# Modulated transformer block: gated mixing, attention, feed-forward, convolution, and expert lookup

A Trainium2 kernel in raw Bass, and a series of changes to it. Each change is traced through the code, then its result is given.

The kernel drives each engine by hand: `Engine.did` counts an engine's finished instructions on its semaphore and returns a mark, and `Engine.wait` makes another engine wait for such a mark. Weights stream through ring slots and are split into a high and a low float32r part; `rows_of` and `toks_of` multiply them in three passes into a PSUM bank from `bank()`, and a `use` callback evacuates the bank and returns the mark kept in `p.free`. 4 is kept in form Background generators (`gate_norm`, `pick`, `attending`) are stepped between projection tiles through `beside[0]`, so that their VectorE, ScalarE and TensorE work is issued among the matmuls. Each attention runs score, softmax with maximum, transpose and weighted sum as a three-stage pipeline over 16 pairs of token block and head, and writes its result to `XH` and `XL`.

## The inputs

The reference program's inputs, by name, type and shape:

~~~text
x: float32 [1, 256, 1024]
c: float32 [1, 1024]
ctx: float32 [1, 256, 1024]
c_ctx: float32 [1024]
w_mod: float32 [2, 1024, 6144]
b_mod: float32 [2, 6144]
norm_g: float32 [2, 2, 1024]
w_in: float32 [1, 1024, 2560]
w_out: float32 [1, 1024, 1024]
ln_v_g: float32 [1, 512]
w_sp: float32 [1, 4, 128, 128]
b_sp: float32 [1, 4, 128]
rpb: float32 [1, 8, 15, 31]
w_pw1: float32 [1, 1024, 2048]
b_pw1: float32 [1, 2048]
w_dw: float32 [1, 31, 1024]
b_dw: float32 [1, 1024]
ln_c_g: float32 [1, 1024]
ln_c_b: float32 [1, 1024]
w_pw2: float32 [1, 1024, 1024]
b_pw2: float32 [1, 1024]
w_ff1: float32 [2, 1024, 4096]
w_ff2: float32 [2, 4096, 1024]
final_g: float32 [1024]
c_2: float32 [1, 1024]
w_ada_2: float32 [1, 1024, 6144]
b_ada_2: float32 [1, 6144]
norm_attn_2: float32 [1, 1024]
norm_ffn_2: float32 [1, 1024]
w_in_2: float32 [1, 1024, 3396]
w_out_2: float32 [1, 1024, 1024]
rel_bias_2: float32 [16, 32]
peer_wq_2: float32 [1, 1024, 2048]
peer_subkeys_2: float32 [1, 8, 2, 128, 128]
peer_u_2: float32 [1, 16384, 1024]
peer_v_2: float32 [1, 16384, 1024]
norm_final_2: float32 [1024]
~~~

## The kernel

This version passes the check below. Parts that the changes do not touch are left out, as marked.

~~~python
from contextlib import ExitStack
import concourse.bass as bass
from concourse import mybir
F32 = mybir.dt.float32
F32R = mybir.dt.float32r
U32 = mybir.dt.uint32
ALU = mybir.AluOpType
ACT = mybir.ActivationFunctionType
AX = mybir.AxisListType
NEG = -1e30
GONE = -3e38
EPS = 1e-6
SLOTS, MSLOTS = 4, 2
SPLITS = 3
COLS = [("c", 8), ("cc", 8), ("c2", 8), ("bm0", 48), ("bm1", 48), ("bm2", 48), ("ng", 32), ("lng", 4),
        ("bpw1", 16), ("wdw", 248), ("bdw", 8), ("lcg", 8), ("lcb", 8), ("bpw2", 8), ("na", 8), ("nf", 8), ("fg", 8)]
class Engine:
    def __init__(self, name, eng, sem):
        self.name, self.eng, self.sem, self.n, self.seen = name, eng, sem, 0, {}
    def wait(self, *marks):
        for m in marks:
            if m is None:
                continue
            if isinstance(m, list):
                self.wait(*m)
                continue
            key, sem, v = m
            if self.seen.get(key, 0) < v:
                self.eng.wait_ge(sem, v)
                self.seen[key] = v
    def did(self, ins):
        self.n += 1
        ins.then_inc(self.sem, 1)
        return (self.name, self.sem, self.n)
class Place:
    def __init__(self, ap, name=None, sem=None):
        self.ap, self.name, self.sem, self.n, self.free, self.here, self.read, self.full = ap, name, sem, 0, [], None, [], None
class Rota:
    def __init__(self, places):
        self.places, self.at = places, -1
    def next(self):
        self.at = (self.at + 1) % len(self.places)
        return self.places[self.at]
def program(nc, A, out):
    ctx = ExitStack()
    with ctx:
        def sb(name, shape, dt=F32):
            return ctx.enter_context(nc.sbuf_tensor(name, shape, dt))
        def sem(name):
            return ctx.enter_context(nc.semaphore(name))
        PE = Engine("pe", nc.tensor, sem("s_pe"))
        V = Engine("v", nc.vector, sem("s_v"))
        S = Engine("s", nc.scalar, sem("s_s"))
        G = Engine("g", nc.gpsimd, sem("s_g"))
        SP = Engine("sp", nc.sync, None)
        te, ve, se, ge = nc.tensor, nc.vector, nc.scalar, nc.gpsimd
        xT = sb("xT", [128, 8, 256])
        cT = sb("cT", [128, 8, 256])
        sq = sb("sq", [128, 8, 256])
        HID = sb("HID", [128, 7168])
        bias = sb("bias", [128, 4096])
        acc = sb("acc", [128, 2, 1024])
        P2 = sb("P2", [128, 2, 512])
        PT2 = sb("PT2", [128, 2, 512])
        On = sb("On", [128, 512])
        ncol = sum(n for _, n in COLS)
        cols = sb("cols", [128, ncol])
        bsp = sb("bsp", [128, 512])
        wsp = sb("wsp", [128, 512])
        ident = sb("ident", [128, 128])
        onesn = sb("onesn", [128, 128])
        ones = sb("ones", [128, 128])
        sc3 = sb("sc3", [128, 4, 8])
        M = sb("M", [128, 4, 48])
        ab = sb("ab", [128, 6, 8])
        rr = sb("rr", [128, 2, 256])
        sums = sb("sums", [128, 64])
        g2row = sb("g2row", [128, 1024])
        identr = sb("identr", [128, 128], F32R)
        early = ctx.enter_context(ExitStack())
        def esb(name, shape, dt=F32):
            return early.enter_context(nc.sbuf_tensor(name, shape, dt))
        ring = sb("ring", [128, SLOTS + MSLOTS, 2048])
        hH, hL = esb("hH", [128, 8, 256], F32R), esb("hL", [128, 8, 256], F32R)
        XB = esb("XB", [128, 4096], F32R)
        XH = XB[:, 0:2048].rearrange("p (k t) -> p k t", k=8)
        XL = XB[:, 2048:4096].rearrange("p (k t) -> p k t", k=8)
        WB = esb("WB", [128, SPLITS, 2, 1024], F32R)
        def f(ap):
            return ap.bitcast(F32)
# ... lines 91 to 94 left out
        banks = [ctx.enter_context(nc.psum_tensor(f"ps{i}", [128, 512], F32)) for i in range(8)]
        B8 = [Place(b) for b in banks]
        psum6, psum4 = Rota(B8[:6]), Rota(B8[:4])
        use4 = [False]
        def bank():
            return (psum4 if use4[0] else psum6).next()
        OB = B8[6:]
        slots = [Place(ring[:, i, :], f"slot{i}", sem(f"s_slot{i}")) for i in range(SLOTS + MSLOTS)]
        slots, mslots = Rota(slots[:SLOTS]), Rota(slots[SLOTS:])
        n_once = [0]
        def once(dst, src, eng=SP, *marks):
            n_once[0] += 1
            s = sem(f"s_once{n_once[0]}")
            eng.wait(*marks)
            eng.eng.dma_start(dst, src).then_inc(s, 16)
            return (f"once{n_once[0]}", s, 16)
        def load(src, ring=slots):
            p = ring.next()
            SP.wait(*p.free)
            assert p.n == 0 or p.free
            p.n += 16
            nc.sync.dma_start(p.ap, src).then_inc(p.sem, 16)
            p.here = (p.name, p.sem, p.n)
            p.free = []
            return p
        m_cols = once(cols[:], A["cols"])
        m_x = once(xT[:], A["xT"], S)
        g0 = G.did(ge.memset(ident[:], 0.0))
        m_ones = G.did(ge.memset(ones[:], 1.0))
        m_onesn = G.did(ge.memset(onesn[:], 1.0 / 1024))
        G.wait(g0)
        m_id = G.did(ge.affine_select(out=ident[:], in_=ident[:], compare_op=ALU.not_equal, fill=1.0, base=0,
                                      pattern=[[-1, 128]], channel_multiplier=1))
        S.wait(m_cols)
        m_sc = []
        for i, nm in ((0, "c"), (1, "cc"), (2, "c2")):
            m_sc.append(S.did(se.activation(sc3[:, i, :], col[nm], ACT.Silu)))
        plan = [("w_in", 1, "toks"), ("w_in", 0, "rows"), ("w_in", 2, "rows"), ("w_in", 3, "rows"), ("w_in", 4, "toks"),
                ("w_out", 0, "rows"), ("w_out", 1, "rows")]
        for i in range(2):
            for s in range(9):
                plan += [(f"ff1_{i}", s, "rows")] if s < 8 else []
                plan += [(f"ff2_{i}", s - 1, "down")] if s else []
            if i == 0:
                plan += [("pw1", s, "rows") for s in range(4)] + [("pw2", s, "rows") for s in range(2)]
        plan += [("w_in2", 6, "rows"), ("w_in2", 0, "rows"), ("w_in2", 1, "rows"), ("w_in2", 2, "toks"),
                 ("w_in2", 5, "toks"), ("w_in2", 3, "rows"), ("w_in2", 4, "rows"), ("w_out2", 0, "rows"), ("w_out2", 1, "rows")]
        plan += [("wq", s, "rows") for s in range(4)]
        plan = [(name, i, kind, u) for name, i, kind in plan for u in range(4)]
        splits = Rota([Place(WB[:, i, :, :]) for i in range(SPLITS)])
        ready, slot, pool_helps = [], [None], [True]
        rate = [0, 0]
        def split_next():
            name, i, kind, u = plan.pop(0)
            if u % 2 == 0:
                slot[0] = load(A[name][2 * i + u // 2])
            w = slot[0]
            v = u % 2
            p = splits.next()
            if kind == "toks":
                src, shape = w.ap[:, 1024 * v:1024 * v + 1024], lambda x: x
            elif kind == "rows":
                src, shape = w.ap.rearrange("p (k c) -> p k c", k=8)[:, :, 128 * v:128 * v + 128], \
                    lambda x: x.rearrange("p (k c) -> p k c", k=8)
            else:
                src, shape = w.ap.rearrange("p (k c) -> p k c", k=4)[:, :, 256 * v:256 * v + 256], \
                    lambda x: x.rearrange("p (k c) -> p k c", k=4)
            hi, lo = p.ap[:, 0, :], p.ap[:, 1, :]
            S.wait(w.here, *p.free)
            t = S.did(se.activation(shape(hi), src, ACT.Copy))
            E = G if pool_helps[0] and (u == 3 or (u == 1 and (kind == "down" or name == "wq"))) else V
# ... lines 166 to 171 left out
        def take(name):
            while len(ready) < SPLITS and plan:
                split_next()
            got = ready.pop(0)
            assert got[0] == name
            rate[1] += rate[0]
            while rate[1] >= 1:
                rate[1] -= 1
                mods()
            PE.wait(got[4])
            return got[2], got[3], got[5]
# ... lines 183 to 206 left out
        def mod_units():
            na, due = 0, None
            for layer, src, sci, cgs in ((0, "um0", 0, range(2, 6)), (1, "um1", 0, range(6)), (2, "um2", 2, range(6))):
                for ci, cg in enumerate(cgs):
                    a, na = na % 2, na + 1
                    for kt in range(8):
# ... lines 213 to 224 left out
                        if k4 == 1:
                            w.free = [t]
                        if kt == 2 and due:
                            mod_total(*due)
                            due = None
                        yield
                    due = (layer, cg, a, t)
            mod_total(*due)
            yield
        m_g2b = once(g2row[:], A["g2b"].partition_broadcast(128), S)
        m_g2row = []
        units = mod_units()
        def mods(n=1):
            for _ in range(n):
                next(units, None)
        nb = [0]
        def rstd(p, scale=1.0):
            i = nb[0] % 2
            nb[0] += 1
            r = rr[:, i, :]
            V.wait(p.full)
            t = V.did(ve.tensor_scalar(r, p.ap[:, 0:256], scale, EPS, ALU.mult, ALU.add))
            p.free = [t]
            S.wait(t)
            t = S.did(se.activation(r, r, ACT.Sqrt))
            V.wait(t)
            t = V.did(ve.reciprocal(r, r))
            return r, t
        sq_free = []
        def moments(src, marks):
            p = bank()
            S.wait(sq_free)
            for kt in range(8):
                S.wait(marks[kt])
                t = S.did(se.activation(sq[:, kt, :], src[:, kt, :], ACT.Square))
                PE.wait(t, m_onesn, *(p.free if kt == 0 else []))
                mm = te.matmul(p.ap[:, 0:256], onesn[:], sq[:, kt, :], start=(kt == 0), stop=(kt == 7))
            p.full = PE.did(mm)
            return p
        def norm(src, marks, a, m_a, b, m_b, hi, lo, stats=None):
            r, t = stats or rstd(moments(src, marks))
            V.wait(t, m_a, sq_free)
            out_marks, his = [], []
            for kt in range(10):
                if kt < 8:
                    t = V.did(ve.scalar_tensor_tensor(out=sq[:, kt, :], in0=src[:, kt, :], scalar=a[:, kt:kt + 1],
                                                      in1=r, op0=ALU.mult, op1=ALU.mult))
                    S.wait(t, m_b)
                    his.append(S.did(se.activation(hi[:, kt, :], sq[:, kt, :], ACT.Identity, bias=b[:, kt:kt + 1])))
                if kt >= 2:
                    k = kt - 2
# ... lines 276 to 279 left out
            return out_marks
        def norm_plain(src, marks, a, dst):
            r, t = rstd(moments(src, marks))
            V.wait(t)
            return [V.did(ve.scalar_tensor_tensor(out=dst[:, kt, :], in0=src[:, kt, :], scalar=a[:, kt:kt + 1],
                                                  in1=r, op0=ALU.mult, op1=ALU.mult)) for kt in range(8)]
        na = [0]
        def affine(layer, half, g, mark):
            i = na[0] % 6
            na[0] += 1
            V.wait(mark)
            t = V.did(ve.scalar_tensor_tensor(out=ab[:, i, :], in0=M[:, layer, 24 * half + 8:24 * half + 16], scalar=1.0,
                                              in1=g, op0=ALU.add, op1=ALU.mult))
            return ab[:, i, :], t, M[:, layer, 24 * half:24 * half + 8]
        beside = [iter(())]
        def rows_of(name, outs, tiles=4):
            for m in range(tiles):
                wh, wl, place = take(name)
                for hi, lo, marks, use in outs:
                    p = bank()
                    PE.wait(*p.free)
                    for kt in range(8):
                        PE.wait(marks[kt])
                        c = slice(kt * 128, kt * 128 + 128)
                        te.matmul(p.ap[:, 0:256], wh[:, c], hi[:, kt, :], start=(kt == 0), stop=False)
                        te.matmul(p.ap[:, 0:256], wh[:, c], lo[:, kt, :], start=False, stop=False)
                        mm = te.matmul(p.ap[:, 0:256], wl[:, c], hi[:, kt, :], start=False, stop=(kt == 7))
                    t = PE.did(mm)
                    place.free = [t]
                    p.free = [use(m, p.ap[:, 0:256], t)]
                    next(beside[0], None)
        def toks_of(name, outs):
            bk = [(o, j, bank()) for o in outs for j in range(2)]
            for u in range(4):
                wh, wl, place = take(name)
                for (hi, lo, marks, use), j, p in bk:
                    PE.wait(*(p.free if u == 0 else []))
                    for i in range(2):
                        kt = 2 * u + i
                        PE.wait(marks[kt])
                        c, r = slice(i * 512, i * 512 + 512), slice(j * 128, j * 128 + 128)
                        te.matmul(p.ap[:, :], hi[:, kt, r], wh[:, c], start=(kt == 0), stop=False)
                        te.matmul(p.ap[:, :], hi[:, kt, r], wl[:, c], start=False, stop=False)
                        mm = te.matmul(p.ap[:, :], lo[:, kt, r], wh[:, c], start=False, stop=(kt == 7))
                    t = PE.did(mm)
                    place.free = [t]
                    if u == 3:
                        p.free = [use(j, p.ap[:, :], t)]
                        next(beside[0], None)
        turn = [0]
        def copy(dst, src, t, scale=None):
            turn[0] += 1
            if turn[0] % 2:
                S.wait(t)
                return S.did(se.activation(dst, src, ACT.Copy))
            V.wait(t)
            return V.did(ve.tensor_copy(dst, src))
        x_sums = moments(xT, [m_x] * 8)
        sums_c, sums_x = HID[:, 0:2048], HID[:, 2048:4096]
        prod = [HID[:, 4096:6144], bias[:, 0:2048], bias[:, 2048:4096]]
        t_c = t_x = None
        t_p = [None] * 3
        for kt in range(8):
            if kt == 3:
                x_stats = rstd(x_sums)
            w = load(A["wm0"][kt], mslots if kt in (4, 5) else slots)
            V.wait(w.here, m_sc[0], t_c)
            S.wait(w.here, m_sc[1], t_p[kt % 3])
# ... lines 348 to 357 left out
        def mod0(sums, t, row):
            p = bank()
            PE.wait(t, m_ones, *p.free)
            for j in range(16):
                mm = te.matmul(p.ap[:, j:j + 1], sums[:, j * 128:j * 128 + 128], ones[:, 0:1], start=True, stop=True)
            V.wait(PE.did(mm), m_cols)
            t = V.did(ve.tensor_tensor(M[:, row, 0:16], p.ap[:, 0:16], col["bm0"][:, 0:16], ALU.add))
            p.free = [t]
            return t
# ... lines 367 to 383 left out
        def use(j, ps, t):
            S.wait(t)
            t_gel[j] = S.did(se.activation(gel[:, j, :], ps, ACT.Gelu_apprx_tanh))
            return t_gel[j]
        toks_of("w_in", [(hH, hL, h_m, use)])
        t_u = []
        def use(m, ps, t):
            S.wait(t)
            t_u.append(S.did(se.activation(uT[:, m, :], ps, ACT.Gelu_apprx_tanh)))
            return t_u[-1]
        rows_of("w_in", [(hH, hL, h_m, use)])
        t_gn = []
        def gate_norm():
            for j in range(2):
                gv = gel[:, j, :].rearrange("p (g c) -> p g c", g=4)
                sv = gsq.rearrange("p (g c) -> p g c", g=4)
                mu, var = sums[:, 48:52], sums[:, 52:56]
                V.wait(t_gel[j])
                V.wait(V.did(ve.tensor_reduce(mu, gv, AX.X, ALU.add)))
                V.wait(V.did(ve.tensor_scalar(mu, mu, 1.0 / 128, None, ALU.mult)))
                V.wait(V.did(ve.tensor_tensor(gv, gv, mu.unsqueeze(2).broadcast_to([128, 4, 128]), ALU.subtract)))
                yield
                V.wait(V.did(ve.tensor_tensor(sv, gv, gv, ALU.mult)))
                V.wait(V.did(ve.tensor_reduce(var, sv, AX.X, ALU.add)))
                t = V.did(ve.tensor_scalar(var, var, 1.0 / 128, EPS, ALU.mult, ALU.add))
                yield
                S.wait(t)
                t = S.did(se.activation(var, var, ACT.Sqrt))
                yield
                V.wait(t)
                V.wait(V.did(ve.reciprocal(var, var)))
                t_gn.append(V.did(ve.tensor_tensor(gv, gv, var.unsqueeze(2).broadcast_to([128, 4, 128]), ALU.mult)))
                V.wait(t_gn[-1])
                yield
        gates = gate_norm()
        beside[0] = gates
        t_q = []
        def use(m, ps, t):
            t_q.append(copy(qT[:, m, :], ps, t))
            return t_q[-1]
        rows_of("w_in", [(hH, hL, h_m, use)])
        m_bias = once(bias[:], A["bias1"], SP, t_x)
        m_Mc = mod0(sums_x, t_x, 3)
        V.wait(m_Mc)
        ca, t_ca = ab[:, 5, :], V.did(ve.scalar_tensor_tensor(out=ab[:, 5, :], in0=M[:, 3, 8:16], scalar=1.0,
                                                             in1=col["ng"][:, 0:8], op0=ALU.add, op1=ALU.mult))
        hc_m = norm(cT, [m_c] * 8, ca, t_ca, M[:, 3, 0:8], m_Mc, XH, XL)
        t_k = []
        def keep(dst, marks, c=slice(0, 256)):
            def use(m, ps, t):
                marks.append(copy(dst[:, m, c], ps, t))
                return marks[-1]
            return use
        rows_of("w_in", [(hH, hL, h_m, keep(kT, t_k)), (XH, XL, hc_m, keep(kT, t_k, slice(256, 512)))])
        t_v = []
        def to_cat(base, n, src, t):
            c = slice(n * 128, n * 128 + 128)
            S.wait(t_v)
            s3 = src.rearrange("p (g c) -> p g c", g=4)
            S.wait(t)
            t = S.did(se.activation(XH[:, base:base + 4, c], s3, ACT.Copy))
            V.wait(t)
            t = V.did(ve.tensor_tensor(XL[:, base:base + 4, c], s3, f(XH[:, base:base + 4, c]), ALU.subtract))
            V.wait(t)
            return t
        for _ in gates:
            pass
        mixed, t_mixed = [gm, On], []
        for n in range(2):
            p = bank()
            PE.wait(t_gn[n], m_wsp, *p.free)
            for g in range(4):
                mm = te.matmul(p.ap[:, g * 128:g * 128 + 128], gel[:, n, g * 128:g * 128 + 128],
                               wsp[:, g * 128:g * 128 + 128], start=True, stop=True)
            t = PE.did(mm)
            V.wait(t, m_bsp, t_u)
            for g in range(4):
                t1 = V.did(ve.scalar_tensor_tensor(out=gsq[:, g * 128:g * 128 + 128], in0=p.ap[:, g * 128:g * 128 + 128],
                                                   scalar=col["lng"][:, g:g + 1], in1=bsp[:, g * 128:g * 128 + 128],
                                                   op0=ALU.mult, op1=ALU.add))
            p.free = [t1]
            V.wait(t1)
            t = V.did(ve.tensor_tensor(mixed[n].rearrange("p (g c) -> p g c", g=4), gsq.rearrange("p (g c) -> p g c", g=4),
                                       uT[:, :, n * 128:n * 128 + 128], ALU.mult))
            t_mixed.append(t)
            V.wait(t)
        toks_of("w_in", [(hH, hL, h_m, keep(vN[:, 0:2, :], t_v, slice(0, 512))),
                         (XH, XL, hc_m, keep(vN[:, 2:4, :], t_v, slice(0, 512)))])
        t_cat = []
        def attending(done, units, keys, q_of, k_of, v_of, score, base, marks, step=lambda: None):
            st, due = {}, []
            PE.wait(m_id, marks)
            def head(i):
                n, h = units[i]
                nk = keys(n)
                p = bank()
                PE.wait(*p.free)
                t = PE.did(te.matmul(p.ap[:, 0:nk], q_of(n, h), k_of(h, nk), start=True, stop=True))
                Pb = P2[:, i % 2, 0:nk]
                prev = st.get(i - 2)
                V.wait(t, prev and prev["t_tr"])
                S.wait(t, prev and prev["t_tr"])
                ts = score(n, h, p.ap, Pb)
                p.free = list(ts)
                V.wait(ts)
                ng = sums[:, 16 + i % 16:17 + i % 16]
                t = V.did(ve.tensor_reduce(ng, Pb, AX.X, ALU.max, negate=True))
                S.wait(t)
                t = S.did(se.activation(Pb, Pb, ACT.Exp, bias=ng, accum_out=sums[:, 8 * n + h:8 * n + h + 1]))
                st[i] = {"t_p": t}
            def turned(i):
                n, h = units[i]
                nk = keys(n)
                p = bank()
                PE.wait(st[i]["t_p"], *p.free)
                for j in range(nk // 128):
                    mm = te.transpose(p.ap[:, j * 128:j * 128 + 128], P2[:, i % 2, j * 128:j * 128 + 128], ident[:])
                t = PE.did(mm)
                st[i]["t_tr"] = t
                eng = V if i % 2 else S
                eng.wait(t, st[i - 2]["t_o"] if i >= 2 else None)
                if i % 2:
                    t = V.did(ve.tensor_copy(PT2[:, i % 2, 0:nk], p.ap[:, 0:nk]))
# ... lines 507 to 510 left out
            def summed(i):
                n, h = units[i]
                nj = keys(n) // 128
                o = B8[4 + 2 * n + h // 4]
                PE.wait(st[i]["t_pt"], *(o.free if h % 4 == 0 else []))
                for j in range(nj):
                    mm = te.matmul(o.ap[:, h % 4 * 128:h % 4 * 128 + 128], PT2[:, i % 2, j * 128:j * 128 + 128], v_of(h, j),
                                   start=(j == 0), stop=(j == nj - 1))
                t = PE.did(mm)
                st[i]["t_o"] = t
                return t if h == 7 else None
            def out(i, t):
                n = units[i][0]
                V.wait(t, st[i]["t_p"], done)
                t1 = V.did(ve.reciprocal(sums[:, 8 * n:8 * n + 8], sums[:, 8 * n:8 * n + 8]))
                V.wait(t1)
                for q in range(2):
                    ov = B8[4 + 2 * n + q].ap.rearrange("p (a z) -> p a z", a=2)
                    o4 = On[:, q * 256:q * 256 + 256].rearrange("p (a z) -> p a z", a=2)
                    r4 = sums[:, 8 * n + 4 * q:8 * n + 4 * q + 4].rearrange("p (a b) -> p a b", a=2)
                    for b in range(2):
                        t1 = V.did(ve.tensor_tensor(o4[:, :, 64 * b:64 * b + 64], ov[:, :, 192 * b:192 * b + 64],
                                                    r4[:, :, b:b + 1].broadcast_to([128, 2, 64]), ALU.mult))
                    B8[4 + 2 * n + q].free = [t1]
                p = bank()
                PE.wait(t1, *p.free)
                for j in range(4):
                    mm = te.transpose(p.ap[:, j * 128:j * 128 + 128], On[:, j * 128:j * 128 + 128], ident[:])
                t = to_cat(base, n, p.ap, PE.did(mm))
                p.free = [t]
                done.append(t)
            for i in range(len(units) + 2):
                if i < len(units):
                    head(i)
                if 1 <= i <= len(units):
                    turned(i - 1)
                if due:
                    out(*due.pop())
                if i >= 2:
                    t = summed(i - 2)
                    if t:
                        due.append((i - 2, t))
                if i == len(units) + 1:
                    out(*due.pop())
                step()
                yield
        def attend(*args):
            use4[0] = True
            done = []
            for _ in attending(done, *args):
                pass
            use4[0] = False
            return done
        V.wait(m_bias)
        bv = bias.rearrange("p (h n k) -> p h n k", h=8, n=2)
        def score(n, h, ps, Pb):
            t2 = S.did(se.activation(Pb[:, 256:512], ps[:, 256:512], ACT.Copy, scale=0.125))
            V.wait(t2)
            t1 = V.did(ve.scalar_tensor_tensor(out=Pb[:, 0:256], in0=ps[:, 0:256], scalar=0.125, in1=bv[:, h, n, :],
                                               op0=ALU.mult, op1=ALU.add))
            return [t1, t2]
        r0 = lambda h: 64 * (h % 2)
        steps = [0]
        def aside():
            if steps[0] in (2, 4):
                n = steps[0] // 2 - 1
                t_cat.append(to_cat(0, n, mixed[n], t_mixed[n]))
            steps[0] += 1
            if steps[0] % 2:
                mods()
        t_cat += attend([(n, h) for n in range(2) for h in range(8)], lambda n: 512,
                        lambda n, h: qT[r0(h):r0(h) + 64, h // 2, n * 128:n * 128 + 128],
                        lambda h, nk: kT[r0(h):r0(h) + 64, h // 2, :],
# ... lines 584 to 587 left out
        def residual(kt0, gate, m_g):
            def use(m, ps, t):
                kt = kt0 + m
                V.wait(t, m_g, x_m[kt])
                x_m[kt] = V.did(ve.scalar_tensor_tensor(out=xT[:, kt, :], in0=ps, scalar=gate[:, kt:kt + 1],
                                                        in1=xT[:, kt, :], op0=ALU.mult, op1=ALU.add))
                return x_m[kt]
            return use
# ... lines 596 to 609 left out
            def tail():
                if tails:
                    s, m, hi, lo, r, t = tails.pop(0)
                    S.wait(t)
                    t = S.did(se.activation(hi[:, m, :], r, ACT.Copy))
                    V.wait(t)
                    t_h[(s, m)] = V.did(ve.tensor_tensor(lo[:, m, :], r, f(hi[:, m, :]), ALU.subtract))
# ... lines 617 to 646 left out
                def use(m, ps, t):
                    r = relu[:, s % 2, m, :]
                    S.wait(t, down_done.get(s - 2), t_h.get((s - 2, m)))
                    t_ps = S.did(se.activation(r, ps, ACT.Relu))
                    G.wait(t_ps)
                    t = G.did(ge.tensor_tensor(r, r, r, ALU.mult))
                    tail()
                    tails.append((s, m, hi, lo, r, t))
                    return t_ps
# ... lines 656 to 680 left out
        ON_V, ON_POOL, ON_PE = (1, 2, 3, 4), (0,), (5, 6, 7)
# ... lines 682 to 705 left out
        def conv_pool(kt):
            G.wait(g_m[kt])
            G.wait(G.did(ge.tensor_scalar(yc[:, kt, :], yp[:, kt, 0:256], wdw[:, 0, kt:kt + 1], col["bdw"][:, kt:kt + 1],
                                          ALU.mult, ALU.add)))
            for k in range(1, 31):
                G.wait(G.did(ge.tensor_scalar(ctmp, yp[:, kt, k:k + 256], wdw[:, k, kt:kt + 1], None, ALU.mult)))
                t = G.did(ge.tensor_tensor(yc[:, kt, :], yc[:, kt, :], ctmp, ALU.add))
                G.wait(t)
            y_m[kt] = t
        taken = [0]
        def use(m, ps, t):
            i = taken[0]
            taken[0] += 1
            kt = i // 2
            if i % 2 == 0:
                S.wait(t, g_m[kt - 4] if kt >= 4 else None)
                g_m[kt] = None
                sig[kt] = S.did(se.activation(sg[:, kt % 4, :], ps, ACT.Sigmoid, bias=col["bpw1"][:, 8 + kt:9 + kt]))
                pump(4)
                return sig[kt]
            V.wait(t, sig[kt], t_pad)
            t = V.did(ve.scalar_tensor_tensor(out=yp[:, kt, 15:271], in0=ps, scalar=col["bpw1"][:, kt:kt + 1],
                                              in1=sg[:, kt % 4, :], op0=ALU.add, op1=ALU.mult))
            g_m[kt] = t
            if kt in ON_POOL:
                conv_pool(kt)
            pump(4)
            return t
# ... lines 734 to 778 left out
            def use(m, ps, t):
                kt = 4 * b + m
                S.wait(t, t_gb)
                t = S.did(se.activation(tmp[:, kt, :], ps, ACT.Identity, bias=ab[:, 4, kt:kt + 1], scale=M[:, 1, 16 + kt:17 + kt]))
                V.wait(t, x_m[kt])
                x_m[kt] = V.did(ve.tensor_tensor(xT[:, kt, :], xT[:, kt, :], tmp[:, kt, :], ALU.add))
                return t
# ... lines 786 to 808 left out
        def use(m, ps, t):
            if m < 2:
                t_iq.append(copy(iq[:, m, :], ps, t))
                return t_iq[-1]
            S.wait(t)
            t1 = S.did(se.activation(sq[:, 0, :], ps, ACT.Square))
            t2 = S.did(se.activation(ik, ps, ACT.Copy))
            t_iq.append(t2)
            q = bank()
            PE.wait(t1, *q.free)
            q.full = PE.did(te.matmul(q.ap[:, 0:256], onesn[:], sq[:, 0, :], start=True, stop=True))
            r, t = rstd(q, 8.0)
            V.wait(t, t2)
            t_iq.append(V.did(ve.tensor_tensor(ik, ik, r, ALU.mult)))
            return t2
        rows_of("w_in2", [(hH, hL, h_m, use)], 3)
        wh, wl, place = take("w_in2")
        for j in range(2):
# ... lines 827 to 838 left out
            p.free = [t_iq[-1]]
        def pick(n):
            nk = 128 * (n + 1)
            for h in range(4):
                yield
                p = bank()
                PE.wait(t_iq, *p.free)
                t = PE.did(te.matmul(p.ap[:, 0:nk], iq[r0(h):r0(h) + 64, h // 2, n * 128:n * 128 + 128],
                                     ik[r0(h):r0(h) + 64, 0:nk], start=True, stop=True))
                V.wait(t, t_iq)
                to = sco if h == 0 else tmp
                t = V.did(ve.tensor_scalar(to[:, 0:nk], p.ap[:, 0:nk], 0.0, iw[:, n, h:h + 1], ALU.max, ALU.mult))
                p.free = [t]
                V.wait(t)
                if h:
                    V.wait(V.did(ve.tensor_tensor(sco[:, 0:nk], sco[:, 0:nk], tmp[:, 0:nk], ALU.add)))
            G.wait(("v", V.sem, V.n))
            t = G.did(ge.affine_select(out=sco[:, 0:nk], in_=sco[:, 0:nk], compare_op=ALU.is_ge, fill=NEG, base=n * 128,
                                       pattern=[[-1, nk]], channel_multiplier=1))
            V.wait(t)
            cur = sco
            for _ in range(8):
                yield
                V.wait(V.did(ve.max(m8, cur[:, 0:nk])))
                V.wait(V.did(ve.match_replace(left[:, 0:nk], m8, cur[:, 0:nk], GONE)))
                cur = left
            V.wait(V.did(ve.tensor_tensor(left[:, 0:nk], left[:, 0:nk], sco[:, 0:nk], ALU.is_equal)))
            t = V.did(ve.tensor_scalar(pen[:, n, 0:nk], left[:, 0:nk], NEG, None, ALU.mult))
            t_pick.append(t)
            V.wait(t)
        t_m, t_d = [], []
        t_pick = []
        picks = (None for n in range(2) for _ in pick(n))
        beside[0] = picks
        for dst, marks, kind in ((mq, t_m, rows_of), (mk, t_m, rows_of), (mv, t_m, toks_of), (dv, t_d, toks_of)):
            kind("w_in2", [(hH, hL, h_m, keep(dst, marks, slice(0, 256) if kind is rows_of else slice(0, 512)))])
        V.wait(m_bias2)
        b2 = bias.rearrange("p (h k) -> p h k", h=16)
        def score(n, h, ps, Pb):
            nk = 128 * (n + 1)
            return [V.did(ve.scalar_tensor_tensor(out=Pb, in0=ps[:, 0:nk], scalar=0.125, in1=b2[:, h, 256 - nk:256],
                                                  op0=ALU.mult, op1=ALU.add))]
        order = [(n, h) for n in range(2) for h in range(8)]
        t_cat = []
        first = attending(t_cat, order, lambda n: 128 * (n + 1),
                          lambda n, h: mq[r0(h):r0(h) + 64, h // 2, n * 128:n * 128 + 128],
                          lambda h, nk: mk[r0(h):r0(h) + 64, h // 2, 0:nk],
                          lambda h, j: mv[:, j, h // 2 * 128:h // 2 * 128 + 128], score, 0, t_m, lambda: next(picks, None))
        beside[0] = (None for _ in iter(lambda: (next(first, None), next(first, None)), 0))
        use4[0] = True
        for dst in (dq, dk):
            rows_of("w_in2", [(hH, hL, h_m, keep(dst, t_d))])
        mods(400)
        slots.places += mslots.places
        for g in (first, picks):
            for _ in g:
                pass
        use4[0] = False
        beside[0] = iter(())
        def score(n, h, ps, Pb):
            nk = 128 * (n + 1)
            V.wait(V.did(ve.scalar_tensor_tensor(out=Pb, in0=ps[:, 0:nk], scalar=0.125, in1=b2[:, 8 + h, 256 - nk:256],
                                                 op0=ALU.mult, op1=ALU.add)))
            return [V.did(ve.tensor_tensor(Pb, Pb, pen[:, n, 0:nk], ALU.add))]
        t_cat += attend(order, lambda n: 128 * (n + 1),
                        lambda n, h: dq[r0(h):r0(h) + 64, h // 2, n * 128:n * 128 + 128],
                        lambda h, nk: dk[r0(h):r0(h) + 64, h // 2, 0:nk],
                        lambda h, j: dv[:, j, h // 2 * 128:h // 2 * 128 + 128], score, 4, t_d)
        t_att = ("v", V.sem, V.n)
        for b in range(2):
            rows_of("w_out2", [(XH, XL, [t_cat] * 8, residual(4 * b, M[:, 2, 16:24], m_M[(2, 2)]))])
        subk = bias[:, 0:2048].rearrange("p (j n) -> p j n", j=16)
        nfrow = bias[:, 2048:3072]
        a, t_a, b = affine(2, 1, col["nf"], [m_M[(2, 4)]])
        h_m = norm(xT, x_m, a, t_a, b, m_M[(2, 3)], hH, hL)
        hN = cT.rearrange("p k t -> p (k t)").rearrange("p (j c) -> p j c", j=2)
        pq = HID[:, 0:4096].rearrange("p (j t) -> p j t", j=16)
# ... lines 916 to 960 left out
        def best16(vals, idx, src, work):
            V.wait(V.did(ve.max(vals[:, 0:8], src)))
            V.did(ve.max_index(idx[:, 0:8], vals[:, 0:8], src))
            V.wait(V.did(ve.match_replace(work, vals[:, 0:8], src, GONE)))
            V.wait(V.did(ve.max(vals[:, 8:16], work)))
            t = V.did(ve.max_index(idx[:, 8:16], vals[:, 8:16], work))
            V.wait(t)
            return t
        def route(n, h):
# ... lines 970 to 974 left out
            c3 = cand.rearrange("p (a b) -> p a b", a=16)
            V.wait(V.did(ve.tensor_tensor(c3, st[:, 2 * h, :].unsqueeze(2).broadcast_to([128, 16, 16]),
                                          st[:, 2 * h + 1, :].unsqueeze(1).broadcast_to([128, 16, 16]), ALU.add)))
            V.wait(t_g.get("last"))
# ... lines 979 to 984 left out
            for s in range(2):
                yield
                if s == 0:
                    S.wait(t_ng)
                    t_g["last"] = S.did(se.activation(ge_[:, h, :], gs, ACT.Exp, bias=ng[:, h:h + 1],
                                                      accum_out=zs[:, h:h + 1]))
                V.wait(V.did(ve.tensor_tensor(eq, io16.unsqueeze(1).broadcast_to([128, 16, 16]),
                                              pf[:, s, :].unsqueeze(2).broadcast_to([128, 16, 16]), ALU.is_equal)))
                V.wait(V.did(ve.tensor_tensor(eq, eq, ixf[:, 2 * h + s, :].unsqueeze(1).broadcast_to([128, 16, 16]), ALU.mult)))
                V.wait(V.did(ve.tensor_reduce(ef[:, s, :], eq, AX.X, ALU.add)))
            V.wait(V.did(ve.scalar_tensor_tensor(out=e1, in0=ef[:, 0, :], scalar=128.0, in1=ef[:, 1, :],
# ... lines 996 to 998 left out
            V.wait(t_g["last"])
            V.wait(V.did(ve.reciprocal(zs[:, h:h + 1], zs[:, h:h + 1])))
            t_g[(n, h)] = V.did(ve.tensor_scalar(ge_[:, h, :], ge_[:, h, :], zs[:, h:h + 1], None, ALU.mult))
            V.wait(t_g[(n, h)])
        routes = (None for n in range(2) for h in range(8) for _ in route(n, h))
        def routed(n, h):
            while (n, h) not in t_eu:
                next(routes, None)
        t_gath = {}
        LOT = 2
# ... lines 1009 to 1050 left out
        def finish(n, t):
# ... lines 1052 to 1062 left out
            V.wait(t)
            V.wait(V.did(ve.reciprocal(ms, ms)))
            t = V.did(ve.scalar_tensor_tensor(out=xN[:, n, :], in0=xN[:, n, :], scalar=ms, in1=nfrow, op0=ALU.mult, op1=ALU.mult))
            return once(out[0, n * 128:n * 128 + 128, :], xN[:, n, :], SP, t)
        rows = Rota([])
        def add_rows(aps_free):
            at = rows.at + 1
            for ap, free in aps_free:
                assert free
                i = len(rows.places)
                rows.places.insert(at, Place(ap, f"row{i}", sem(f"s_row{i}")))
                rows.places[at].free = free
                at += 1
        lots = [(n, h, k0) for n in range(2) for h in range(8) for k0 in range(0, 16, LOT)]
        queue = []
        def ask():
            n, h, k0 = lots.pop(0)
            routed(n, h)
            queue.append((n, h, k0, gather(n, h, k0)))
        def dotted():
            g = queue.pop(0)
            pending.append((*g, dot(*g)))
        def behind():
            n, h, k0, got, t = pending.pop(0)
            t = mix(n, h, k0, got, t)
            if h == 7 and k0 == 16 - LOT:
                fin.append(finish(n, t))
        def more_rows():
            got = [slots.places[(at[0] + i) % len(slots.places)] for i in range(LOT)]
            at[0] += LOT
            add_rows([(p.ap, p.free) for p in got])
            ask()
# ... lines 1095 to 1099 left out
        for s in range(4):
            def use(m, ps, t):
                t_pq.append(copy(pq[:, 4 * s + m, :], ps, t))
                t = t_pq[-1]
                if m % 2:
                    scores(0, 2 * s + m // 2)
                if (s, m) >= (0, 2) and (s, m) < (3, 0):
                    next(routes)
                if (s, m) == (1, 3):
                    at.append(slots.at - 2)
                    routed(0, 0)
                    more_rows()
                if (s, m) in ((2, 1), (3, 1)):
                    more_rows()
                if (s, m) == (3, 0):
                    dotted()
                if (s, m) == (3, 2):
                    behind()
                    dotted()
                if (s, m) == (3, 3):
                    ask()
                return t
# ... lines 1122 to 1124 left out
            for j in range(2):
                for q in range(2):
                    p = bank()
                    PE.wait(m_idr, *p.free)
                    for k in range(4):
                        PE.wait(h_m[4 * q + k])
                        o = p.ap[:, k * 128:k * 128 + 128]
                        te.matmul(o, hH[:, 4 * q + k, j * 128:j * 128 + 128], identr[:], start=True, stop=False)
# ... lines 1133 to 1167 left out
def kernel(**inputs):
# ... lines 1169 to 1172 left out
    def column(v):
        return v.reshape(-1, 128).T
    def streamed(w):
        n = w.shape[1] // 512
        return np.ascontiguousarray(w.reshape(4, 2, 128, n, 512).transpose(3, 0, 2, 1, 4).reshape(4 * n, 128, 1024)
                                    .reshape(n, 2, 2, 128, 1024).transpose(0, 1, 3, 2, 4).reshape(2 * n, 128, 2048))
    def tiled(w, c=256):
        k, n = w.shape
        return np.ascontiguousarray(w.reshape(k // 128, 128, n // c, c).transpose(2, 1, 0, 3).reshape(n // c, 128, k // 128 * c))
    def units(w):
        return np.ascontiguousarray(w.reshape(4, 2, 128, 6, 1024).transpose(3, 0, 2, 1, 4).reshape(24, 128, 2048))
    def channels(v):
        return np.ascontiguousarray(v[0].T.reshape(8, 128, 256).transpose(1, 0, 2))
# ... lines 1186 to 1199 left out
    def blocks(w, kinds):
        return np.concatenate([(tiled if k == "r" else streamed)(w[:, 512 * i:512 * i + 512]) for i, k in enumerate(kinds)])
# ... lines 1202 to 1233 left out
    aps = {k: nc.dram_tensor(f"in_{k}", v.shape, mybir.dt.from_np(v.dtype), kind="ExternalInput").ap() for k, v in arr.items()}
    out = nc.dram_tensor("out_0", (1, 256, 1024), F32, kind="ExternalOutput").ap()
# ... lines 1236 to 1239 left out
~~~

## The check

Each version is built for the chip and then run in the instruction-level simulator with its race detector on. The run must end, and the outputs must be finite and agree with the reference within bounds. A version can fail by a data race (a PSUM bank conflict among them), a semaphore race, a deadlock, NaN or inf, wrong values, a read of memory that it has not written, or a refusal by the build. The simulator fills memory that was never written with NaN and refuses most reads of bytes that still belong to an earlier tile.

## Change 1, to the kernel above

~~~diff
--- before.py
+++ after.py
@@ -291,7 +291,6 @@
             t = V.did(ve.scalar_tensor_tensor(out=ab[:, i, :], in0=M[:, layer, 24 * half + 8:24 * half + 16], scalar=1.0,
                                               in1=g, op0=ALU.add, op1=ALU.mult))
             return ab[:, i, :], t, M[:, layer, 24 * half:24 * half + 8]
-        beside = [iter(())]
         def rows_of(name, outs, tiles=4):
             for m in range(tiles):
                 wh, wl, place = take(name)
@@ -307,7 +306,6 @@
                     t = PE.did(mm)
                     place.free = [t]
                     p.free = [use(m, p.ap[:, 0:256], t)]
-                    next(beside[0], None)
         def toks_of(name, outs):
             bk = [(o, j, bank()) for o in outs for j in range(2)]
             for u in range(4):
@@ -325,7 +323,6 @@
                     place.free = [t]
                     if u == 3:
                         p.free = [use(j, p.ap[:, :], t)]
-                        next(beside[0], None)
         turn = [0]
         def copy(dst, src, t, scale=None):
             turn[0] += 1
@@ -416,10 +413,11 @@
                 V.wait(t_gn[-1])
                 yield
         gates = gate_norm()
-        beside[0] = gates
+        beside = [gates]
         t_q = []
         def use(m, ps, t):
             t_q.append(copy(qT[:, m, :], ps, t))
+            next(gates)
             return t_q[-1]
         rows_of("w_in", [(hH, hL, h_m, use)])
         m_bias = once(bias[:], A["bias1"], SP, t_x)
~~~

`rows_of` and `toks_of` no longer step `beside[0]`; the `qT` callback steps `gates` itself, and later generators advance only where they are drained. Two things are to be checked: whether `gates` normalises both halves of `gel` before the `wsp` matmuls, and whether `first` and `picks`, run after the `dq` and `dk` projections, complete `t_cat` and `pen` before their readers.

`gate_norm` yields four times for each of two values of `j`. `rows_of` calls the `qT` callback four times, so four bare `next(gates)` meet eight yields, and `for _ in gates:` issues the rest. `gates` calls no `bank()`, so stepping it before `p.free` is set hands out no bank. `t_gn` then holds two VectorE marks, and `PE.wait(t_gn[n], m_wsp, *p.free)` orders each half of `gel` before its matmuls.

`rows_of` sets `p.free` for all eight `dq` and `dk` tiles before `for g in (first, picks):` begins, with `use4[0]` still true. Scratch comes from `B8[:4]` while `summed` accumulates in `B8[4:]`. The 18 trips of `first` append two marks from `out` to `t_cat` and step `picks` 18 times; the loop over `picks` runs its remaining steps.

`pick` ends with `V.wait(t)` on its write of `pen`, and VectorE itself reads `pen` in the next `score`. The second attention adds two marks, and `[t_cat] * 8` makes TensorE wait on all four before `w_out2`.

Verdict: it passes the check.

Result: the version passed the check.

## Change 2, on top of change 1

~~~diff
--- before.py
+++ after.py
@@ -75,6 +75,7 @@
         ab = sb("ab", [128, 6, 8])
         rr = sb("rr", [128, 2, 256])
         sums = sb("sums", [128, 64])
+        half = sb("half", [128, 1])
         g2row = sb("g2row", [128, 1024])
         identr = sb("identr", [128, 128], F32R)
         early = ctx.enter_context(ExitStack())
@@ -120,6 +121,7 @@
         m_cols = once(cols[:], A["cols"])
         m_x = once(xT[:], A["xT"], S)
         g0 = G.did(ge.memset(ident[:], 0.0))
+        m_half = G.did(ge.memset(half[:], -0.5))
         m_ones = G.did(ge.memset(ones[:], 1.0))
         m_onesn = G.did(ge.memset(onesn[:], 1.0 / 1024))
         G.wait(g0)
@@ -138,7 +140,7 @@
             if i == 0:
                 plan += [("pw1", s, "rows") for s in range(4)] + [("pw2", s, "rows") for s in range(2)]
         plan += [("w_in2", 6, "rows"), ("w_in2", 0, "rows"), ("w_in2", 1, "rows"), ("w_in2", 2, "toks"),
-                 ("w_in2", 5, "toks"), ("w_in2", 3, "rows"), ("w_in2", 4, "rows"), ("w_out2", 0, "rows"), ("w_out2", 1, "rows")]
+                 ("w_in2", 3, "rows"), ("w_in2", 4, "rows"), ("w_in2", 5, "toks"), ("w_out2", 0, "rows"), ("w_out2", 1, "rows")]
         plan += [("wq", s, "rows") for s in range(4)]
         plan = [(name, i, kind, u) for name, i, kind in plan for u in range(4)]
         splits = Rota([Place(WB[:, i, :, :]) for i in range(SPLITS)])
@@ -245,10 +247,8 @@
             V.wait(p.full)
             t = V.did(ve.tensor_scalar(r, p.ap[:, 0:256], scale, EPS, ALU.mult, ALU.add))
             p.free = [t]
-            S.wait(t)
-            t = S.did(se.activation(r, r, ACT.Sqrt))
-            V.wait(t)
-            t = V.did(ve.reciprocal(r, r))
+            G.wait(t, m_half)
+            t = G.did(ge.tensor_tensor(r, r, half[:, 0:1].broadcast_to([128, 256]), ALU.pow))
             return r, t
         sq_free = []
         def moments(src, marks):
@@ -413,7 +413,6 @@
                 V.wait(t_gn[-1])
                 yield
         gates = gate_norm()
-        beside = [gates]
         t_q = []
         def use(m, ps, t):
             t_q.append(copy(qT[:, m, :], ps, t))
@@ -430,6 +429,7 @@
         def keep(dst, marks, c=slice(0, 256)):
             def use(m, ps, t):
                 marks.append(copy(dst[:, m, c], ps, t))
+                next(gates, None)
                 return marks[-1]
             return use
         rows_of("w_in", [(hH, hL, h_m, keep(kT, t_k)), (XH, XL, hc_m, keep(kT, t_k, slice(256, 512)))])
@@ -865,11 +865,11 @@
             t_pick.append(t)
             V.wait(t)
         t_m, t_d = [], []
-        t_pick = []
-        picks = (None for n in range(2) for _ in pick(n))
-        beside[0] = picks
-        for dst, marks, kind in ((mq, t_m, rows_of), (mk, t_m, rows_of), (mv, t_m, toks_of), (dv, t_d, toks_of)):
+        for dst, marks, kind in ((mq, t_m, rows_of), (mk, t_m, rows_of), (mv, t_m, toks_of),
+                                 (dq, t_d, rows_of), (dk, t_d, rows_of), (dv, t_d, toks_of)):
             kind("w_in2", [(hH, hL, h_m, keep(dst, marks, slice(0, 256) if kind is rows_of else slice(0, 512)))])
+        mods(400)
+        slots.places += mslots.places
         V.wait(m_bias2)
         b2 = bias.rearrange("p (h k) -> p h k", h=16)
         def score(n, h, ps, Pb):
@@ -877,22 +877,17 @@
             return [V.did(ve.scalar_tensor_tensor(out=Pb, in0=ps[:, 0:nk], scalar=0.125, in1=b2[:, h, 256 - nk:256],
                                                   op0=ALU.mult, op1=ALU.add))]
         order = [(n, h) for n in range(2) for h in range(8)]
-        t_cat = []
-        first = attending(t_cat, order, lambda n: 128 * (n + 1),
-                          lambda n, h: mq[r0(h):r0(h) + 64, h // 2, n * 128:n * 128 + 128],
-                          lambda h, nk: mk[r0(h):r0(h) + 64, h // 2, 0:nk],
-                          lambda h, j: mv[:, j, h // 2 * 128:h // 2 * 128 + 128], score, 0, t_m, lambda: next(picks, None))
-        beside[0] = (None for _ in iter(lambda: (next(first, None), next(first, None)), 0))
-        use4[0] = True
-        for dst in (dq, dk):
-            rows_of("w_in2", [(hH, hL, h_m, keep(dst, t_d))])
-        mods(400)
-        slots.places += mslots.places
-        for g in (first, picks):
-            for _ in g:
-                pass
-        use4[0] = False
-        beside[0] = iter(())
+        t_pick = []
+        picks = (None for n in range(2) for _ in pick(n))
+        def pick_on():
+            next(picks, None)
+            next(picks, None)
+        t_cat = attend(order, lambda n: 128 * (n + 1),
+                       lambda n, h: mq[r0(h):r0(h) + 64, h // 2, n * 128:n * 128 + 128],
+                       lambda h, nk: mk[r0(h):r0(h) + 64, h // 2, 0:nk],
+                       lambda h, j: mv[:, j, h // 2 * 128:h // 2 * 128 + 128], score, 0, t_m, pick_on)
+        for _ in picks:
+            pass
         def score(n, h, ps, Pb):
             nk = 128 * (n + 1)
             V.wait(V.did(ve.scalar_tensor_tensor(out=Pb, in0=ps[:, 0:nk], scalar=0.125, in1=b2[:, 8 + h, 256 - nk:256],
~~~

`rstd` takes its inverse root by a GpSimd power, all six `w_in2` projections precede the first attention, `picks` runs inside that attention, and `keep` steps `gates`. Two things are to be checked: whether every access to an `rr` slot is ordered against the GpSimd write by a wait, and whether the reordered `plan` delivers each `w_in2` block to the projection that takes it.

VectorE writes `r` with `tensor_scalar`; `G.wait(t, m_half)` covers that write and the memset of `half`, and the power with exponent -0.5 then runs in place. The returned GpSimd mark is waited for by `V.wait(t, m_a, sq_free)` in `norm`, `V.wait(t)` in `norm_plain`, `V.wait(t, y_m)` before the products of `yc` with `r`, and `V.wait(t, t2)` before the `ik` product. These readers are VectorE instructions, and the slot's next writer, two `rstd` calls later, is VectorE's `tensor_scalar`; in `norm`, ScalarE waits for each such reader with `S.wait(t, m_b)` and VectorE then waits for ScalarE with `V.wait(his[k])`, so VectorE knows its reads complete before that write.

Block 6 of `w_in2` gives four units, three to `rows_of` and one to the bare `take`. The plan then lists 0 rows, 1 rows, 2 toks, 3 rows, 4 rows, 5 toks, and the loop takes `mq`, `mk`, `mv`, `dq`, `dk`, `dv` by the same kinds, four units each. `load(A[name][2 * i + u // 2])` indexes by block, so position does not change the data.

`pick_on` makes 36 steps in 18 trips against 24 yields, so `pen` is complete before the second attention.

Verdict: it passes the check.

Result: the version passed the check.

## Change 3, on top of change 2

~~~diff
--- before.py
+++ after.py
@@ -75,7 +75,6 @@
         ab = sb("ab", [128, 6, 8])
         rr = sb("rr", [128, 2, 256])
         sums = sb("sums", [128, 64])
-        half = sb("half", [128, 1])
         g2row = sb("g2row", [128, 1024])
         identr = sb("identr", [128, 128], F32R)
         early = ctx.enter_context(ExitStack())
@@ -121,7 +120,6 @@
         m_cols = once(cols[:], A["cols"])
         m_x = once(xT[:], A["xT"], S)
         g0 = G.did(ge.memset(ident[:], 0.0))
-        m_half = G.did(ge.memset(half[:], -0.5))
         m_ones = G.did(ge.memset(ones[:], 1.0))
         m_onesn = G.did(ge.memset(onesn[:], 1.0 / 1024))
         G.wait(g0)
@@ -247,8 +245,10 @@
             V.wait(p.full)
             t = V.did(ve.tensor_scalar(r, p.ap[:, 0:256], scale, EPS, ALU.mult, ALU.add))
             p.free = [t]
-            G.wait(t, m_half)
-            t = G.did(ge.tensor_tensor(r, r, half[:, 0:1].broadcast_to([128, 256]), ALU.pow))
+            S.wait(t)
+            t = S.did(se.activation(r, r, ACT.Sqrt))
+            V.wait(t)
+            t = V.did(ve.reciprocal(r, r))
             return r, t
         sq_free = []
         def moments(src, marks):
@@ -291,6 +291,7 @@
             t = V.did(ve.scalar_tensor_tensor(out=ab[:, i, :], in0=M[:, layer, 24 * half + 8:24 * half + 16], scalar=1.0,
                                               in1=g, op0=ALU.add, op1=ALU.mult))
             return ab[:, i, :], t, M[:, layer, 24 * half:24 * half + 8]
+        beside = [iter(())]
         def rows_of(name, outs, tiles=4):
             for m in range(tiles):
                 wh, wl, place = take(name)
@@ -306,6 +307,7 @@
                     t = PE.did(mm)
                     place.free = [t]
                     p.free = [use(m, p.ap[:, 0:256], t)]
+                    next(beside[0], None)
         def toks_of(name, outs):
             bk = [(o, j, bank()) for o in outs for j in range(2)]
             for u in range(4):
@@ -323,6 +325,7 @@
                     place.free = [t]
                     if u == 3:
                         p.free = [use(j, p.ap[:, :], t)]
+                        next(beside[0], None)
         turn = [0]
         def copy(dst, src, t, scale=None):
             turn[0] += 1
~~~

`rstd` returns to the ScalarE square root and VectorE reciprocal, `half` and its memset go, and `rows_of` and `toks_of` step a new `beside[0]`, initially an empty iterator. Two things are to be checked: whether stepping `beside[0]` leaves the order of work and the use of banks correct, and whether `rr` is read only after the mark that `rstd` now returns.

`beside = [iter(())]` holds an iterator with no items, so each `next(beside[0], None)` returns at once and issues nothing. In the version it starts from, `keep` steps `gates` by name and the attention steps `picks` through `pick_on`; the assignments to `beside[0]` were taken out of the code. Both new calls also stand after `p.free = [use(...)]`, so the bank is released by mark before they run. These calls leave the rotation of banks and the order of work unchanged, and the plan's 3, 4, 5 still meet `dq`, `dk`, `dv`.

In `rstd` VectorE's `tensor_scalar` writes `r`, `S.wait(t)` orders the `Sqrt` after it, and `V.wait(t)` orders the `reciprocal` after the `Sqrt`. The caller receives the `reciprocal` mark. `norm` waits for it with `V.wait(t, m_a, sq_free)`, `norm_plain` with `V.wait(t)`, the products of `yc` with `r` with `V.wait(t, y_m)`, and the `ik` product with `V.wait(t, t2)`, each before its first read of `r`. With the power gone `rstd` needs neither `half` nor `m_half`, and `affine` uses that name only for its own parameter.

Verdict: it passes the check.

Result: the version passed the check.

## Change 4, to the kernel above

~~~diff
--- before.py
+++ after.py
@@ -416,10 +416,10 @@
                 V.wait(t_gn[-1])
                 yield
         gates = gate_norm()
-        beside[0] = gates
         t_q = []
         def use(m, ps, t):
             t_q.append(copy(qT[:, m, :], ps, t))
+            next(gates)
             return t_q[-1]
         rows_of("w_in", [(hH, hL, h_m, use)])
         m_bias = once(bias[:], A["bias1"], SP, t_x)
~~~

`gates` is no longer put into `beside[0]`; the `qT` callback steps it directly, before `rows_of` sets `p.free`, and the `kT` projection steps nothing. Two things are to be checked: whether `gates` has a yield left for each bare `next(gates)`, and whether the rest of `gate_norm` is issued before the `wsp` matmuls wait on `t_gn[n]` and read `gel`.

`rows_of` runs the `qT` callback four times, for four tiles and one entry in `outs`. `gate_norm` has four yields in each of its two trips, eight in all, so each bare `next(gates)` stops at a yield and none ends the generator. The body of `gate_norm` calls no `bank()`, so the order of `next(gates)` and the assignment to `p.free` does not matter to any bank. `rows_of` itself steps `beside[0]`, at this point the empty `iter(())`, which issues nothing.

The four steps finish `j` 0: the append to `t_gn` stands before the fourth yield. `t_gel[1]` was set by the earlier `toks_of`, so `for _ in gates:` runs all of `j` 1, and it stands above the mixing loop. Each entry of `t_gn` is the mark of VectorE's last product into that half of `gel`, and `PE.wait(t_gn[n], m_wsp, *p.free)` waits for it before `gel` is read as the stationary operand. Later, `beside[0] = picks` replaces the empty iterator, so `picks` and `first` are stepped by the same lines and after the same `p.free` assignments.

Verdict: it passes the check.

Result: the version passed the check.
